# A change to a kernel

A Trainium2 kernel in raw Bass. Each change is traced through the code before it is run; then its result is given, and at the end why.

## The inputs

From the reference program:

~~~python
D_MODEL = 1024
BATCH = 1
SEQ = 256
DEPTH = 2
HEAD_DIM = 64
MIX_WIDTH = D_MODEL
A_HEADS = 4
DIFF_QK_DIM = HEAD_DIM // 2
DIFF_V_DIM = HEAD_DIM
B_HEADS = 6
C_HEADS = 6
DILATED_PATTERNS = ((128, 1), (512, 4), (2048, 16))
Q_BLOCK = 128
ROPE_THETA = 10000.0
D_FF = 2816
CONV_WIDTH = 3
NORM_EPS = 1e-6
SUBLN_EPS = 1e-5
FORGET_BIAS_INIT = 4.0
A_Q = A_HEADS * 2 * DIFF_QK_DIM
A_K = A_HEADS * 2 * DIFF_QK_DIM
A_V = A_HEADS * DIFF_V_DIM
B_W = B_HEADS * HEAD_DIM
C_W = C_HEADS * HEAD_DIM
IN_COLS = A_Q + A_K + A_V + 3 * B_W + 3 * C_W + C_HEADS
GRID_W = 64
EPS = 1e-6
NA_HEADS = 6
NA_WIN_H = 8
NA_WIN_W = 16
A_WIDTH = NA_HEADS * HEAD_DIM
MLA_HEADS = 6
MLA_Q_RANK = 256
MLA_KV_RANK = 128
MLA_NOPE = 64
MLA_ROPE = 32
MLA_QK = MLA_NOPE + MLA_ROPE
MLA_V = 64
B_WIDTH = MLA_HEADS * MLA_V
CONV_GROUPS = 4
CONV_CH = CONV_GROUPS * HEAD_DIM
CONV_W = 3
C_WIDTH = CONV_CH
D_MIX = A_WIDTH + B_WIDTH + C_WIDTH
IN_COLS_2 = sum(IN_SIZES)
N_EXPERTS = 16
EXPERT_FF = 1024
def setup_inputs(seed=0):
    out = dict(first_inputs(seed))
    for name, value in second_inputs(seed + 1).items():
        if name != "x":
            out[name + "_2"] = value
    return out
def setup_inputs(seed=0):
    import zlib
    import numpy as np
    out = dict(_drawn_inputs(seed))
    spreads = {}
    factors = {'g_attn': 3.952,
     'diff_lambda': 3.565,
     'subln_g': 5.825,
     'g_mlp': 3.276,
     'conv_b': 4.23,
     'q_norm_a_2': 3.117,
     'k_norm_a_2': 3.32,
     'cq_norm_2': 3.652,
     'q_norm_b_2': 3.806,
     'k_norm_b_2': 3.653,
     'b_router_2': 8.0}
    for name, (base, spread) in spreads.items():
        noise = np.random.default_rng([zlib.crc32(name.encode()), seed]).standard_normal(out[name].shape)
        drawn = base * np.exp(spread * noise) if base else spread * noise
        out[name] = jnp.asarray(drawn.astype(out[name].dtype))
    for name, factor in factors.items():
        out[name] = (out[name] * factor).astype(out[name].dtype)
    return out
~~~

## The kernel

This version passes the check below. Parts that the changes do not touch are left out, as marked.

~~~python
import math
import numpy as np
import concourse.bass as bass
from concourse import mybir
from contextlib import ExitStack
F32 = mybir.dt.float32
ALU = mybir.AluOpType
ACT = mybir.ActivationFunctionType
AX = mybir.AxisListType
P = 128
T = 256
NC_ = T // P
D = 1024
KD = D // P
DEPTH = 2
N = 512
# ... lines 17 to 25 left out
EXP, CAP, EFF = 16, 32, 1024
EG = 4
# ... lines 28 to 36 left out
SLOTS = 6
TILE = 4096
# ... lines 39 to 41 left out
B1_TILES = (
    [("mod", i) for i in range(4)]
    + [t for i, j in enumerate(IN1_ORDER) for t in [("in", j)] + ([("mod", MOD_AT[i])] if i in MOD_AT else [])]
    + [("out", i) for i in range(2)]
    + [t for i in range(UPT) for t in ([("up", i)] + ([("mod", 10 + i // 6)] if i in (3, 6) else []))]
    + [("down", i) for i in range((FCH + 3) // 4)]
)
B1_AT = {t: i for i, t in enumerate(B1_TILES)}
B1_N = -(-len(B1_TILES) // SLOTS) * SLOTS
IN2_ORDER = (2, 3, 0, 1, 4)
B2_TILES = [("in", i) for i in IN2_ORDER[0:4]] + [("small", 0), ("in", IN2_ORDER[4]), ("out", 0), ("out", 1)]
B2_AT = {t: i for i, t in enumerate(B2_TILES)}
B2_HEAD = -(-len(B2_TILES) // SLOTS) * SLOTS
# ... lines 55 to 61 stand in the diff
    for name, n in (("E", 384), ("ones", P), ("causal", 384), ("mult", 384), ("tri", T), ("colmask", GRID),
                    ("cosA", 64), ("sinA", 64), ("cosB", 128), ("sinB", 128), ("cosM", 64), ("sinM", 64),
                    ("iota", CAP), ("invN", 6), ("inv64", 24), ("invC", 4), ("inv96", 24), ("invD", 2), ("eps5", 8),
                    ("eps6", 28),
                    ("half", 28), ("lam", 4), ("rows32", 4), ("rows64", 2)):
        TAB[name] = (at, n)
        at += n
    return at
NTAB = _tab()
C1 = {"g_attn": (0, 8), "g_mlp": (8, 8), "b_mod": (16, 48), "conv_w": (64, 66), "conv_b": (130, 22)}
# ... lines 72 to 75 left out
NCOLS = 2 * NC1 + 8 + 2 * NC2
R1 = {"subln": (0, 64), "fb": (64, 6), "lam": (70, 128)}
NR1 = 198
R2 = {"qnb": (0, 96), "knb": (96, 96), "router": (192, 16)}
# ... lines 80 to 119 left out
ONCE = ("const_loaded", "csil", "rpb_clear", "rpb_loaded", "qk_free",
        "router_loaded", "fin_sumsq", "fin_rstd", "out_stored", "once_pool")
# ... lines 122 to 124 left out
        self.sems, self.turn, self.counts, self.step = sems, turn, counts, step
        self.sent, self.last = {}, None
# ... lines 127 to 131 left out
        self.last = (name, self.sent[name])
# ... lines 133 to 139 left out
def two_blocks(nc, a, out):
    ctx = ExitStack()
    with ctx:
        def sb(name, shape):
            return ctx.enter_context(nc.sbuf_tensor(name, shape, F32))
        ring = sb("ring", [P, SLOTS, TILE])
        router = sb("router", [P, DEPTH * KD * EXP])
# ... lines 147 to 149 left out
        cols = sb("cols", [P, NCOLS])
# ... lines 151 to 155 left out
        sm = sb("sm", [P, 3, N])
        pT = sb("pT", [P, 2, N])
        gbuf = sb("gbuf", [P, 3072])
        sc = sb("sc", [P, 768])
        ps = [ctx.enter_context(nc.psum_tensor(f"ps{i}", [P, N], F32)) for i in range(8)]
# ... lines 161 to 199 left out
        assert at[0] <= 768
# ... lines 201 to 203 left out
        E = tb("E")
        ident = E[:, P:2 * P]
# ... lines 206 to 208 left out
        h8 = hT[:, :].rearrange("p (k t) -> p k t", k=KD)
        xn = wide[:, 0:2048].rearrange("p (c d) -> p c d", c=2)
# ... lines 211 to 228 left out
        xsT = wide[:, 2048:3072].rearrange("p (k s) -> p k s", k=KD)
        hid = wide[:, 3072:4096]
        hidT = wide[:, 4096:5120].rearrange("p (k s) -> p k s", k=KD)
        ysb = wide[:, 5120:6144]
        selP = sm[:, 0, 0:256].rearrange("p (c e s) -> p c e s", c=2, e=EG)
        selG = sm[:, 0, 256:512].rearrange("p (c e s) -> p c e s", c=2, e=EG)
# ... lines 235 to 240 left out
        copies = nc.dram_tensor("bias_copies", [DEPTH, NAH * 7, GRID, P], F32, kind="Internal").ap()
        sems = {}
        for name in (*COUNTS, *ONCE, "tile_done"):
            sems[name] = ctx.enter_context(nc.semaphore(name))
        tile_done = sems.pop("tile_done")
        arrived = [ctx.enter_context(nc.semaphore(f"slot_loaded{i}")) for i in range(SLOTS)]
        def arrivals(tiles):
            seen, at_ = [0] * SLOTS, []
            for t, kind in enumerate(tiles):
                two = kind[0] == "up" or (tiles is B2_TILES and kind == ("in", 0))
                n = 32 if two else 48 if kind[0] == "small" else 16
                seen[t % SLOTS] += n
                at_.append(seen[t % SLOTS])
# ... lines 254 to 260 stand in the diff
        def b2_loaded(L, t):
# ... lines 262 to 268 stand in the diff
            return L * B1_N + (SLOTS + t + 1)
        def b2_used(L, t):
            return L * B2_N + (DEPTH * B1_N + SLOTS + t + 1)
        def g_used(L, g, j):
# ... lines 273 to 278 stand in the diff
        def cc2(name, i=0, n=1):
            o, _ = C2[name]
            return ccol[:, o + i:o + i + n]
        def map1(m):
            kind, h = ("B", m) if m < A0 else ("A", m - A0) if m < A0 + 2 * AH else ("C", m - A0 - 2 * AH)
            if kind == "A":
                return dict(kind=kind, q=qT[:, h // 4, :], k=kT[:, h, :], v=B1_V["A"] + HD * (h // 2),
                            scale=32 ** -0.5, h=h // 2, part=h % 2)
            o = 0 if kind == "B" else 3
            return dict(kind=kind, q=qT[:, 2 + o + h // 2, :], k=kT[:, 8 + 2 * o + h, :],
                        v=B1_V[kind] + HD * h, scale=HD ** -0.5, h=h)
        def map2(m):
            if m < NAH:
                return dict(kind="N", q=qT[:, m // 2, :], k=kN[:, m, :], scale=HD ** -0.5, h=m)
            t = xqk[m % 2]
            return dict(kind="M", q=t[0:MQK, 0:T], k=t[0:MQK, T:2 * T], scale=MQK ** -0.5, h=m - NAH)
        block = ctx.enter_context(nc.Block())
        @block.sync
        def _(sp):
            sp.dma_start(cols[:, :], a["cols"]).then_inc(sems["const_loaded"], 16)
# ... lines 299 to 306 stand in the diff
                    dst = slot_at(t)
                    sem = arrived[t % SLOTS]
                    d8 = dst.rearrange("p (k n) -> p k n", k=KD)
                    if kind == "mod":
                        src = a["w_mod"][bass.ds(L, 1), :, j * N:(j + 1) * N].rearrange("l (k p) n -> p (l k) n", p=P)
                        sp.dma_start(d8, src).then_inc(sem, 16)
                    elif kind == "in":
                        w = min(N, IN1 - j * N)
                        src = a["w_in"][bass.ds(L, 1), :, j * N:j * N + w].rearrange("l (k p) n -> p (l k) n", p=P)
                        sp.dma_start(d8[:, :, 0:w], src).then_inc(sem, 16)
                    elif kind == "out":
                        src = a["w_out"][bass.ds(L, 1), :, j * N:(j + 1) * N].rearrange("l (k p) n -> p (l k) n", p=P)
                        sp.dma_start(d8, src).then_inc(sem, 16)
                    elif kind == "up":
                        for half in range(2):
                            o = half * DFF + j * 256
                            src = a["w_up"][bass.ds(L, 1), :, o:o + 256].rearrange("l (k p) n -> p (l k) n", p=P)
                            sp.dma_start(d8[:, :, half * 256:half * 256 + 256], src).then_inc(sem, 16)
                    else:
                        nf = min(4, FCH - 4 * j)
                        src = a["w_down"][bass.ds(L, 1), 4 * j * P:(4 * j + nf) * P, :]
                        sp.dma_start(dst.rearrange("p (f n) -> p f n", f=4)[:, 0:nf, :],
                                     src.rearrange("l (f p) n -> p (l f) n", p=P)).then_inc(sem, 16)
            sp.wait_ge(sems["qk_free"], 16)
            with sp.Fori(0, DEPTH) as L:
                for t, (kind, j) in enumerate(B2_TILES):
                    sp.wait_ge(tile_done, L * B2_N + (DEPTH * B1_N + t + 1))
                    dst = slot_at(t)
                    sem = arrived[t % SLOTS]
                    d8 = dst.rearrange("p (k n) -> p k n", k=KD)
                    if kind == "in":
                        w = min(N, IN2 - j * N)
                        src = a["w_in_2"][bass.ds(L, 1), :, j * N:j * N + w].rearrange("l (k p) n -> p (l k) n", p=P)
                        if j == 0:
                            sp.dma_start(d8[:, 4:8, 0:w], src[:, 4:8, :]).then_inc(sem, 16)
                            sp.dma_start(d8[:, 0:4, 0:w], src[:, 0:4, :]).then_inc(sem, 16)
                        else:
                            sp.dma_start(d8[:, :, 0:w], src).then_inc(sem, 16)
                    elif kind == "out":
                        src = a["w_out_2"][bass.ds(L, 1), :, j * N:(j + 1) * N].rearrange("l (k p) n -> p (l k) n", p=P)
                        sp.dma_start(d8, src).then_inc(sem, 16)
                    else:
                        sp.dma_start(dst[:, 0:1152].rearrange("p (k n) -> p k n", k=2),
                                     a["w_uq_2"][bass.ds(L, 1)].rearrange("l (k p) n -> p (l k) n", p=P))\
                            .then_inc(sem, 16)
                        sp.dma_start(dst[:, 1152:1920].rearrange("p (k n) -> p k n", k=1),
                                     a["w_ukv_2"][bass.ds(L, 1)].rearrange("l p n -> p l n")).then_inc(sem, 16)
                        sp.dma_start(dst[:, 2048:2816],
                                     a["conv_w_2"][bass.ds(L, 1)].rearrange("l i n -> l (i n)").to_broadcast([P, 768])
                                     ).then_inc(sem, 16)
                rel = copies[bass.ds(L, 1)].rearrange("l (h r) c m -> (l h) r (c m)", h=NAH)
                for c in range(2):
                    for r in range(2):
                        for key_row in range(4):
                            src = rel[:, 3 - (2 * c + r) + key_row, 63:63 + 127 * GRID]\
                                .rearrange("h (c m) -> c h m", m=127)[:, :, 0:GRID]
# ... lines 363 to 374 stand in the diff
            sp.wait_ge(sems["out_stored"], 16)
        @block.tensor
        def _(pe):
            mm = nc.tensor.matmul
            pe.sem_inc(tile_done, SLOTS)
            pe.wait_ge(sems["const_loaded"], 16 * 4)
            def transpose_chunk(c, src, j):
                for k in (2 * j, 2 * j + 1):
                    o = (2 * (k % 2) + c) * P
                    last = nc.tensor.transpose(ps[4 + j][:, o:o + P], src(k, c), ident)
                return last
            def transpose_8(s, src, name):
                for j in range(4):
# ... lines 388 to 398 stand in the diff
                wt = slot_at(t).rearrange("p (k n) -> p k n", k=KD)
                b = 2 * (i % 2)
                for c in range(2):
                    for k in range(KD):
                        last = mm(ps[b + c][:, 0:w], lhs[:, k, c * P:(c + 1) * P], wt[:, k, 0:w],
                                  start=k == 0, stop=k == KD - 1)
                    if c == 0 and half:
                        last.then_inc(half, 1)
                last.then_inc(tile_done, used)
            def score(s, pre, mp, m, keys):
                if m >= 2:
                    pe.wait_ge(*s.at(pre + "scores_read", m - 1))
                for c in range(2):
                    o, n = keys[c]
                    last = mm(ps[4 + m % 2][:, o:o + n], mp["q"][:, c * P:(c + 1) * P], mp["k"][:, 0:n],
                              start=True, stop=True)
                last.then_inc(s.up(pre + "scores_done"), 1)
            def flip(s, pre, m, blocks):
                pe.wait_ge(*s.at(pre + "probs_ready", m + 1))
                if m >= 2:
                    pe.wait_ge(*s.at(pre + "probsT_ready", m - 1))
                for i, (c, kc) in enumerate(blocks):
                    last = nc.tensor.transpose(ps[6 + m % 2][:, i * P:(i + 1) * P],
                                               sm[:, m % 3, i * P:(i + 1) * P], ident)
                last.then_inc(s.up(pre + "probs_flipped"), 1)
            def weigh(s, pre, m, blocks, v):
                pe.wait_ge(*s.at(pre + "probsT_ready", m + 1))
                if m >= 2:
                    pe.wait_ge(*s.at(pre + "out_read", m - 1))
                for i, (c, kc) in enumerate(blocks):
                    first = kc == 0
                    final = i + 1 == len(blocks) or blocks[i + 1][0] != c
                    last = mm(ps[2 + m % 2][:, c * HD:(c + 1) * HD], pT[:, m % 2, i * P:(i + 1) * P], v(kc),
                              start=first, stop=final)
                last.then_inc(s.up(pre + "out_done"), 1)
            with pe.Fori(0, DEPTH) as L:
                s = Count(sems, L, COUNTS, "b1_dve_step")
                def modulation(i):
# ... lines 437 to 443 left out
                    if i // 2 in (2, 5):
                        last = mm(ps[b][:, :], ones, acc[:, i % 2, :], start=True, stop=True)
                    else:
                        for q in range(4):
                            last = mm(ps[b][:, q:q + 1], acc[:, i % 2, q * P:(q + 1) * P], ones[:, 0:1],
                                      start=True, stop=True)
                    last.then_inc(tile_done, 1)
# ... lines 451 to 456 left out
                def qk_flip(u):
                    if u >= 2:
                        pe.wait_ge(*s.at("b1_qk_ready", u - 1))
                    for i in range(4):
                        b, c = 2 * u + i // 2, i % 2
                        kind, o = ("A", b) if b < 4 else ("B", b - 4) if b < 10 else ("C", b - 10)
                        col = B1_Q[kind] + o * P
                        last = nc.tensor.transpose(ps[6 + u % 2][:, i * P:(i + 1) * P],
                                                   proj1[:, c, col:col + P], ident)
                    last.then_inc(s.up("b1_qk_flipped"), 1)
                for i, j in enumerate(IN1_ORDER):
# ... lines 468 to 472 left out
                    linear(t, i, h8, min(N, IN1 - j * N))
# ... lines 474 to 485 left out
                def cumsum(first, n):
                    n2 = nlf.rearrange("p (c h) -> p c h", c=2)
                    for h in range(first, first + n):
                        o = ps[h // 2 % 2][:, (h % 2) * T:(h % 2 + 1) * T]
                        mm(o[:, 0:P], n2[:, 0, h:h + 1].to_broadcast([P, P]), tri[:, 0:P], start=True, stop=True)
                        mm(o[:, P:T], n2[:, 0, h:h + 1].to_broadcast([P, P]), ones, start=True, stop=False)
                        last = mm(o[:, P:T], n2[:, 1, h:h + 1].to_broadcast([P, P]), tri[:, 0:P],
# ... lines 493 to 495 left out
                    if first + n == CH:
                        mm(ps[1][:, 0:6], tri[:, 0:P], n2[:, 0, :], start=True, stop=True)
                        mm(ps[1][:, 6:12], ones, n2[:, 0, :], start=True, stop=False)
                        last = mm(ps[1][:, 6:12], tri[:, 0:P], n2[:, 1, :], start=False, stop=True)
# ... lines 500 to 527 left out
                for j in range(2):
                    t = B1_AT[("out", j)]
                    pe.wait_ge(*b1_loaded(L, t))
                    linear(t, j, h8, N, half=s.up("b1_half_out_done"))
# ... lines 532 to 534 left out
                for j in range(UPT):
                    t = B1_AT[("up", j)]
                    pe.wait_ge(*b1_loaded(L, t))
                    wt = slot_at(t).rearrange("p (k n) -> p k n", k=KD)
                    if j >= 2:
                        pe.wait_ge(*s.at("b1_product_ready", j - 1))
                    for half in (1, 0):
                        for f in range(2):
                            for k in range(KD):
                                o = half * 256 + f * P
                                last = mm(ps[2 * (j % 2) + half][:, f * T:(f + 1) * T], wt[:, k, o:o + P], h8[:, k, :],
                                          start=k == 0, stop=k == KD - 1)
                    last.then_inc(tile_done, 1)
# ... lines 548 to 551 left out
                for j in range(nd):
                    t = B1_AT[("down", j)]
                    pe.wait_ge(*b1_loaded(L, t))
                    wt = slot_at(t).rearrange("p (f n) -> p f n", f=4)
                    def down(q, c, n):
                        f = 4 * j + q
                        return mm(ps[4 + 2 * c + n][:, :], prod[:, f, c * P:(c + 1) * P],
                                  wt[:, q, n * N:(n + 1) * N], start=f == 0, stop=f == FCH - 1)
# ... lines 560 to 571 left out
                    last.then_inc(tile_done, 1 if j < nd - 1 else 1 + B1_N - len(B1_TILES))
                s.end()
            with pe.Fori(0, DEPTH) as L:
                s = Count(sems, L, COUNTS, "b2_dve_step")
                transpose_stream(s, "b2_", 0)
                pe.wait_ge(*s.at("b2_stream_by_dve", 4))
                pe.wait_ge(*s.at("b2_stream_by_act", 4))
                def block_flip(n, u):
# ... lines 580 to 582 left out
                    for i in range(2 * nb):
                        b, c = 2 * u + i // 2, i % 2
                        col = b * P if b < 6 else CQ2 + (b - 6) * P
                        last = nc.tensor.transpose(ps[6 + n % 2][:, i * P:(i + 1) * P], proj2[:, c, col:col + P], ident)
                    last.then_inc(s.up("b2_qk_flipped"), 1)
                small = slot_at(B2_AT[("small", 0)])
                uq = small[:, 0:1152].rearrange("p (k n) -> p k n", k=2)
                ukv = small[:, 1152:1920]
                for i, j in enumerate(IN2_ORDER):
# ... lines 592 to 596 left out
                    linear(t, i, h8, min(N, IN2 - j * N), used=2 if i == 4 else 1)
# ... lines 598 to 601 left out
                    if i == 2:
                        pe.wait_ge(*b2_loaded(L, B2_AT[("small", 0)]))
                        pe.wait_ge(*s.at("b2_qk_ready", 2))
                        for c in range(2):
                            for hf in range(2):
                                for k in range(2):
                                    last = mm(ps[4 + 2 * hf + c][:, 0:288], cT[:, k, c * P:(c + 1) * P],
                                              uq[:, k, hf * 288:(hf + 1) * 288], start=k == 0, stop=k == 1)
# ... lines 610 to 612 left out
                        for c in range(2):
                            for hf in range(2):
                                last = mm(ps[4 + 2 * hf + c][:, 0:384], cT[:, 2, c * P:(c + 1) * P],
                                          ukv[:, hf * 384:(hf + 1) * 384], start=True, stop=True)
# ... lines 617 to 623 left out
                def shifts():
# ... lines 625 to 629 left out
                    mm(o, E[:, 127:255], v0[0], start=True, stop=False)
                    mm(o, E[:, 129:257], v2[0], start=False, stop=False)
                    mm(o, E[:, 1:129], v2[1], start=False, stop=True)
                    o = ps[0][:, 256:512]
                    mm(o, E[:, 127:255], v0[1], start=True, stop=False)
                    mm(o, E[:, 255:383], v0[0], start=False, stop=False)
                    last = mm(o, E[:, 129:257], v2[1], start=False, stop=True)
                    last.then_inc(s.up("b2_shifts_done"), 1)
                blocks = [(0, 0), (0, 1), (1, 0), (1, 1)]
                def head_flip(m):
# ... lines 640 to 645 left out
                    for i in range(4):
                        src = (qb, kb)[i // 2][:, i % 2, h * MQK:(h + 1) * MQK]
                        last = nc.tensor.transpose(ps[m % 2][0:MQK, i * P:(i + 1) * P], src, ident)
                    last.then_inc(s.up("b2_head_flipped"), 1)
                def score2(m):
                    if m >= NAH:
                        pe.wait_ge(*s.at("b2_head_ready", m - NAH + 1))
                    score(s, "b2_", map2(m), m, ALL_KEYS)
                for m in range(2):
                    score2(m)
                for m in range(MAPS2 + 1):
# ... lines 657 to 662 left out
                    if m < MAPS2:
                        flip(s, "b2_", m, blocks)
                    if m >= 1:
                        h = m - 1
                        v = (lambda kc: proj2[:, kc, VA2 + HD * h:VA2 + HD * (h + 1)]) if h < NAH else \
                            (lambda kc: vb[:, kc, h - NAH, :])
                        weigh(s, "b2_", h, blocks, v)
                pe.wait_ge(*s.at("b2_mixed_ready", 1))
                ocol = [0, 128, 256, 1152, 1280, 1408, HC2, HC2 + P]
                transpose_8(s, lambda k, c: proj2[:, c, ocol[k]:ocol[k] + P], "b2_heads_flipped")
                pe.wait_ge(*s.at("b2_heads_by_dve", 2))
                pe.wait_ge(*s.at("b2_heads_by_act", 2))
                for j in range(2):
                    tt = B2_AT[("out", j)]
# ... lines 677 to 683 stand in the diff
                    for k in range(KD):
                        last = mm(ps[0][:, c * EXP:(c + 1) * EXP], h8[:, k, c * P:(c + 1) * P],
                                  router[:, bass.ds(L * KD * EXP + k * EXP, EXP)],
                                  start=k == 0, stop=k == KD - 1)
                last.then_inc(s.up("b2_logits_done"), 1)
                pe.wait_ge(*s.at("b2_affinity_ready", 1))
                for c in range(2):
                    last = nc.tensor.transpose(ps[1][0:EXP, c * P:(c + 1) * P], aff[:, c * EXP:(c + 1) * EXP], ident)
                last.then_inc(s.up("b2_affinity_flipped"), 1)
                pe.wait_ge(*s.at("b2_slots_ready", 1))
                mm(ps[0][:, 0:1], ones, ones[:, 0:1], start=True, stop=True)
                for c in range(2):
                    last = nc.tensor.transpose(ps[0][:, c * EXP:(c + 1) * EXP], rcum[0:EXP, c * P:(c + 1) * P],
                                               ident[0:EXP, 0:EXP])
                last.then_inc(s.up("b2_slots_flipped"), 1)
                s.end()
                with pe.Fori(0, GROUPS) as g:
                    s = Count(sems, L * GROUPS + g, COUNTS, "g_dve_step")
                    pe.wait_ge(*s.at("g_chosen", 1))
                    for hf in range(2):
# ... lines 704 to 710 stand in the diff
                    for c in range(2):
                        last = nc.tensor.transpose(ps[6][:, c * P:(c + 1) * P],
                                                   selG[:, c, :, :].rearrange("p e s -> p (e s)"), ident)
                    last.then_inc(s.up("g_weights_flipped"), 1)
                    pe.wait_ge(*s.at("g_rows_by_dve", 1))
                    pe.wait_ge(*s.at("g_rows_by_act", 1))
                    def experts(part, lhs, bank):
# ... lines 718 to 730 stand in the diff
                    for hf in range(2):
# ... lines 732 to 738 stand in the diff
                    pe.wait_ge(*s.at("g_hidden_by_act", 1))
                    experts(2, hidT, 6)
                    pe.wait_ge(*s.at("g_result_by_act", 1))
                    pe.wait_ge(*s.at("g_result_by_dve", 1))
                    for i in range(4):
                        c, n = i // 2, i % 2
                        if i >= 2:
                            pe.wait_ge(*s.at("g_scatter_added", i - 1))
                        mm(ps[4 + i % 2][:, :], pgT[:, c, :], ysb[:, n * N:(n + 1) * N], start=True, stop=True)\
# ... lines 748 to 750 left out
        def _(act):
# ... lines 752 to 757 left out
            av(csil, cols[:, 2 * NC1:2 * NC1 + 8], ACT.Silu).then_inc(sems["csil"], 1)
            act.dma_start(copies.rearrange("l h c m -> (l h) c m"), src).then_inc(sems["qk_free"], 16)
            def norm_act(s, pre, added=None):
                for c in range(2):
                    if added:
                        act.wait_ge(*s.at(added[c], 1))
                    nc.scalar.activation(xn[:, c, :], x[:, c, :], ACT.Square, accum_out=ss[:, c:c + 1])\
                        .then_inc(s.up(pre + "sumsq"), 1)
            def evac_hT(s, pre, which, scale, bias):
                for j in (1, 3):
                    act.wait_ge(*s.at(pre + "stream_flipped", 4 * which + j + 1))
                    for i in range(2):
                        k = 2 * j + i
                        kw = dict(bias=bias(k)) if bias else {}
                        av(h8[:, k, :], ps[4 + j][:, i * T:(i + 1) * T], ACT.Identity, scale=scale(k), **kw)\
                            .then_inc(s.up(pre + "stream_by_act"), 1)
            def exps(s, pre, m, keys):
                act.wait_ge(*s.at(pre + "max_ready", m + 1))
                for c in range(2):
# ... lines 777 to 779 left out
                    i.then_inc(s.up(pre + "probs_ready" if c else None), 1)
            def pt_copy(s, pre, m, n):
                act.wait_ge(*s.at(pre + "probs_flipped", m + 1))
                if m >= 2:
                    act.wait_ge(*s.at(pre + "out_done", m - 1))
                av(pT[:, m % 2, 0:n], ps[6 + m % 2][:, 0:n], ACT.Copy).then_inc(s.up(pre + "probsT_ready"), 1)
            with act.Fori(0, DEPTH) as L:
                s = Count(sems, L, COUNTS, "b1_act_step")
                for c, added in enumerate(("b1_half_layer_added", "b1_layer_added")):
                    act.wait_ge(sems[added], L + 1)
                    av(xn[:, c, :], x[:, c, :], ACT.Square, accum_out=ss[:, c:c + 1]).then_inc(s.up("b1_sumsq"), 1)
                act.dma_start(gates[:, :, :].rearrange("p (i n) m -> p i (n m)", i=2),
                              a["b_mod"].rearrange("l (s d) -> l s d", s=6)[bass.ds(L, 1), 2::3, :]
# ... lines 793 to 810 left out
                for i, j in enumerate(IN1_ORDER):
                    act.wait_ge(tile_done, b1_used(L, B1_AT[("in", j)]))
                    w = min(N, IN1 - j * N)
                    av(proj1[:, 0, j * N:j * N + w], ps[2 * (i % 2)][:, 0:w], ACT.Copy)\
# ... lines 815 to 844 left out
            for c, added in enumerate(("b1_half_layer_added", "b1_layer_added")):
                act.wait_ge(sems[added], DEPTH + 1)
                av(xn[:, c, :], x[:, c, :], ACT.Square, accum_out=ss[:, c:c + 1]).then_inc(sems["fin_sumsq"], 1)
            with act.Fori(0, DEPTH) as L:
                s = Count(sems, L, COUNTS, "b2_act_step")
                for c, added in enumerate(("b2_half_layer_added", "b2_layer_added")):
                    act.wait_ge(sems[added], L + 1)
                    av(xn[:, c, :], x[:, c, :], ACT.Square, accum_out=ss[:, c:c + 1]).then_inc(s.up("b2_sumsq"), 1)
                evac_hT(s, "b2_", 0, lambda k: cc2("norm_mix", k), None)
                def block_store(n, u):
                    act.wait_ge(*s.at("b2_qk_flipped", n + 1))
                    for i in range(2 if u < 4 else 1):
# ... lines 857 to 865 left out
                        col = cc2("qn") if b < 3 else cc2("cq", b - 6) if b < 8 else cc2("ckv")
                        av(dst, src, ACT.Copy, scale=col).then_inc(s.up("b2_qk_ready" if final else None), 1)
                for i, j in enumerate(IN2_ORDER):
                    act.wait_ge(tile_done, b2_used(L, B2_AT[("in", j)]))
                    w = min(N, IN2 - j * N)
                    av(proj2[:, 0, j * N:j * N + w], ps[2 * (i % 2)][:, 0:w], ACT.Copy)\
                        .then_inc(s.up("b2_proj_by_act"), 1)
                    if i == 0:
                        act.wait_ge(*s.at("b2_proj_by_dve", 1))
                        for c in range(2):
                            for q, (o, n) in enumerate(((CQ2, 256), (CKV2, 128))):
# ... lines 877 to 883 left out
                    if i == 2:
                        for hf in range(2):
                            act.wait_ge(*s.at("b2_uq_done", hf + 1))
                            av(qb[:, 0, hf * 288:(hf + 1) * 288], ps[4 + 2 * hf][:, 0:288], ACT.Copy)\
                                .then_inc(s.up("b2_uq_by_act"), 1)
                        for hf in range(2):
                            act.wait_ge(*s.at("b2_kv_done", hf + 1))
                            v = ps[4 + 2 * hf][:, 0:384].rearrange("p (h n) -> p h n", h=3)
                            av(kb[:, 0, hf * 288:(hf + 1) * 288].rearrange("p (h n) -> p h n", h=3)[:, :, 0:64],
                               v[:, :, 0:64], ACT.Copy).then_inc(s.up(), 1)
                            av(vb[:, 0, 3 * hf:3 * hf + 3, :], v[:, :, 64:128], ACT.Copy)\
# ... lines 895 to 909 left out
                for m in range(MAPS2 + 1):
# ... lines 911 to 914 left out
                    if m < MAPS2:
                        exps(s, "b2_", m, ALL_KEYS)
                    if m >= 1:
                        pt_copy(s, "b2_", m - 1, 512)
# ... lines 919 to 928 left out
                norm_act(s, "b2_", ("b2_half_mixer_added", "b2_mixer_added"))
                evac_hT(s, "b2_", 1, lambda k: cc2("norm_ffn", k), None)
                act.wait_ge(*s.at("b2_logits_ready", 1))
                for c in range(2):
                    i = av(affe[:, c * EXP:(c + 1) * EXP], aff[:, c * EXP:(c + 1) * EXP], ACT.Exp,
# ... lines 934 to 936 left out
                with act.Fori(0, GROUPS) as g:
                    s = Count(sems, L * GROUPS + g, COUNTS, "g_act_step")
# ... lines 939 to 946 left out
                    act.wait_ge(tile_done, g_used(L, g, KD - 1))
                    for n in range(2):
                        av(hid[:, n * N:(n + 1) * N], ps[n][:, :], ACT.Silu).then_inc(s.up("g_gate_silu"), 1)
# ... lines 950 to 952 left out
                    act.wait_ge(tile_done, g_used(L, g, G_TILES - 1))
                    av(ysb[:, 0:N], ps[6][:, :], ACT.Copy).then_inc(s.up("g_result_by_act"), 1)
                    s.end()
        @block.gpsimd
        def _(pool):
# ... lines 958 to 965 left out
            def norm_pool(s, pre, which):
                for c in range(2):
                    pool.wait_ge(*s.at(pre + "sumsq", 2 * which + c + 1))
# ... lines 969 to 1031 left out
        def _(dve):
# ... lines 1033 to 1038 left out
            def norm_dve(s, pre, which):
                for c in range(2):
                    dve.wait_ge(*s.at(pre + "rstd", 2 * which + c + 1))
                    nc.vector.tensor_scalar(xn[:, c, :], x[:, c, :], rs[:, c:c + 1], None, ALU.mult)\
                        .then_inc(s.up(pre + "normed"), 1)
            def evac_hT(s, pre, which, scale, bias):
                for j in (0, 2):
                    dve.wait_ge(*s.at(pre + "stream_flipped", 4 * which + j + 1))
                    for i in range(2):
# ... lines 1048 to 1051 left out
                        ins.then_inc(s.up(pre + "stream_by_dve"), 1)
# ... lines 1053 to 1064 left out
            def row_max(s, pre, m):
                dve.wait_ge(*s.own())
                nc.vector.tensor_reduce(nmx[:, 2 * m:2 * m + 2], sm[:, m % 3, :].rearrange("p (c k) -> p c k", c=2),
                                        AX.X, ALU.max, negate=True).then_inc(s.up(pre + "max_ready"), 1)
            def out_norm(s, pre, m, dst):
                dve.wait_ge(*s.at(pre + "out_done", m + 1))
                nc.vector.reciprocal(rden[:, 2 * m:2 * m + 2], den[:, 2 * m:2 * m + 2]).then_inc(s.up(), 1)
                dve.wait_ge(*s.own())
                tt(dst, ps[2 + m % 2][:, 0:2 * HD].rearrange("p (c d) -> p c d", c=2),
                   rden[:, 2 * m:2 * m + 2].unsqueeze(2).to_broadcast([P, 2, HD]), ALU.mult)\
                    .then_inc(s.up(pre + "out_read"), 1)
            with dve.Fori(0, DEPTH) as L:
                s = Count(sems, L, COUNTS, "b1_dve_step")
                cp(ccol[:, 0:NC1], cols[:, bass.ds(L * NC1, NC1)]).then_inc(s.up(), 1)
                cp(crow[:, 0:NR1], rows[:, bass.ds(L * NR1, NR1)]).then_inc(s.up(), 1)
                cp(lcur, tab[:, bass.ds(L * 2 + TAB["lam"][0], 2)]).then_inc(s.up(), 1)
# ... lines 1081 to 1087 left out
                def accumulate(i):
                    t = B1_AT[("mod", i)]
                    dve.wait_ge(*b1_loaded(L, t))
                    if i >= 2:
                        dve.wait_ge(tile_done, b1_used(L, B1_AT[("mod", i - 2)]))
                    wt = slot_at(t).rearrange("p (k n) -> p k n", k=KD)
                    ts(acc[:, i % 2, :], wt[:, 0, :], csil[:, 0:1], None, ALU.mult).then_inc(s.up(), 1)
                    for k in range(1, KD):
                        dve.wait_ge(*s.own())
                        stt(acc[:, i % 2, :], wt[:, k, :], csil[:, k:k + 1], acc[:, i % 2, :], ALU.mult, ALU.add)\
                            .then_inc(s.up("b1_mod_summed" if k == KD - 1 else None), 1)
                def mod_out(i):
                    dve.wait_ge(tile_done, b1_used(L, B1_AT[("mod", i)]))
# ... lines 1101 to 1142 left out
                for i, j in enumerate(IN1_ORDER):
                    if i in MOD_AT:
                        accumulate(MOD_AT[i])
                    dve.wait_ge(tile_done, b1_used(L, B1_AT[("in", j)]))
                    w = min(N, IN1 - j * N)
                    cp(proj1[:, 1, j * N:j * N + w], ps[2 * (i % 2) + 1][:, 0:w]).then_inc(s.up("b1_proj_by_dve"), 1)
# ... lines 1149 to 1237 left out
                for n in range(2):
                    dve.wait_ge(*s.at("b1_half_out_done", n + 1))
                    residual(2 * n, 0, n, 0, "b1_half_mixer_added" if n else None, 2 * n)
                    dve.wait_ge(tile_done, b1_used(L, B1_AT[("out", n)]))
# ... lines 1242 to 1244 left out
                def conv(j):
                    dve.wait_ge(tile_done, b1_used(L, B1_AT[("up", j)]))
# ... lines 1247 to 1273 left out
                for c in range(2):
                    for n in range(2):
                        if (c, n) != (1, 1):
                            dve.wait_ge(*s.at("b1_down_done", 2 * c + n + 1))
                        else:
                            dve.wait_ge(tile_done, b1_used(L, B1_AT[end]))
# ... lines 1280 to 1282 left out
            dve.wait_ge(sems["qk_free"], 16 * (DEPTH + 1))
# ... lines 1284 to 1287 left out
            with dve.Fori(0, DEPTH) as L:
                s = Count(sems, L, COUNTS, "b2_dve_step")
                cp(ccol[:, 0:NC2], cols[:, bass.ds(L * NC2 + (2 * NC1 + 8), NC2)]).then_inc(s.up(), 1)
                cp(crow[:, 0:NR2], rows[:, bass.ds(L * NR2 + 2 * NR1, NR2)]).then_inc(s.up(), 1)
# ... lines 1292 to 1323 left out
                for i, j in enumerate(IN2_ORDER):
                    dve.wait_ge(tile_done, b2_used(L, B2_AT[("in", j)]))
                    w = min(N, IN2 - j * N)
                    cp(proj2[:, 1, j * N:j * N + w], ps[2 * (i % 2) + 1][:, 0:w]).then_inc(s.up("b2_proj_by_dve"), 1)
                    if i == 0:
                        dve.wait_ge(*s.at("b2_compressed_rstd", 1))
                        for c in range(2):
                            for q, (o, n) in enumerate(((CQ2, 256), (CKV2, 128))):
# ... lines 1332 to 1334 left out
                    if i == 2:
                        for hf in range(2):
                            dve.wait_ge(*s.at("b2_uq_done", hf + 3))
                            cp(qb[:, 1, hf * 288:(hf + 1) * 288], ps[5 + 2 * hf][:, 0:288])\
                                .then_inc(s.up("b2_uq_by_dve"), 1)
                        for hf in range(2):
                            dve.wait_ge(*s.at("b2_kv_done", hf + 3))
                            v = ps[5 + 2 * hf][:, 0:384].rearrange("p (h n) -> p h n", h=3)
                            cp(kb[:, 1, hf * 288:(hf + 1) * 288].rearrange("p (h n) -> p h n", h=3)[:, :, 0:64],
                               v[:, :, 0:64]).then_inc(s.up(), 1)
                            cp(vb[:, 1, 3 * hf:3 * hf + 3, :], v[:, :, 64:128]).then_inc(s.up("b2_kv_by_dve"), 1)
# ... lines 1346 to 1374 left out
                def mask2(m):
# ... lines 1376 to 1386 left out
                    row_max(s, "b2_", m)
                def out2(m):
                    o = HD * m if m < NAH else 1152 + HD * (m - NAH)
                    out_norm(s, "b2_", m, proj2[:, :, o:o + HD])
# ... lines 1391 to 1420 left out
                for i in range(4):
# ... lines 1422 to 1424 left out
                    else:
                        dve.wait_ge(tile_done, b2_used(L, B2_AT[("out", n)]))
                    xv = x[:, c, n * N:(n + 1) * N]
                    tt(xv, ps[i][:, :], xv, ALU.add)\
                        .then_inc(s.up({2: "b2_half_mixer_added", 3: "b2_mixer_added"}.get(i)), 1)
                norm_dve(s, "b2_", 1)
                evac_hT(s, "b2_", 1, lambda k: cc2("norm_ffn", k), None)
# ... lines 1432 to 1434 left out
                tt(a3, ps[0][:, 0:32].rearrange("p (c e) -> p c e", c=2),
                   crow[:, 192:208].unsqueeze(1).to_broadcast([P, 2, EXP]), ALU.add)\
# ... lines 1437 to 1442 left out
                tt(a3, e3, rd2.unsqueeze(2).to_broadcast([P, 2, EXP]), ALU.mult)\
                    .then_inc(s.up("b2_affinity_ready"), 1)
                dve.wait_ge(*s.at("b2_affinity_flipped", 1))
                work, sel, cum = rscratch[0:EXP, :], rsel[0:EXP, :], rcum[0:EXP, :]
                cp(work, ps[1][0:EXP, 0:T]).then_inc(s.up(), 1)
                for r in range(CAP // 8):
                    settle(s)
                    nc.vector.max(m8[0:EXP, :], work).then_inc(s.up(), 1)
                    settle(s)
                    nc.vector.match_replace(work, m8[0:EXP, :], work, -1.0).then_inc(s.up(), 1)
# ... lines 1453 to 1455 left out
                nc.vector.tensor_tensor_scan(cum, ones[0:EXP, 0:1].to_broadcast([EXP, T]), sel, 0.0,
# ... lines 1457 to 1463 left out
                with dve.Fori(0, GROUPS) as g:
                    s = Count(sems, L * GROUPS + g, COUNTS, "g_dve_step")
                    s3 = slot.rearrange("p (c e) -> p c e", c=2)
                    io = tb("iota").unsqueeze(1).to_broadcast([P, EG, CAP])
                    for c in range(2):
                        tt(selP[:, c, :, :], s3[:, c, bass.ds(g * EG, EG)].unsqueeze(2).to_broadcast([P, EG, CAP]),
                           io, ALU.is_equal).then_inc(s.up("g_chosen" if c else None), 1)
                    dve.wait_ge(*s.own())
                    for c in range(2):
                        tt(selG[:, c, :, :], selP[:, c, :, :],
                           a3[:, c, bass.ds(g * EG, EG)].unsqueeze(2).to_broadcast([P, EG, CAP]),
# ... lines 1475 to 1480 left out
                    dve.wait_ge(tile_done, g_used(L, g, 2 * KD - 1))
                    for n in range(2):
                        hv = hid[:, n * N:(n + 1) * N]
# ... lines 1484 to 1487 left out
                    dve.wait_ge(tile_done, g_used(L, g, G_TILES - 1))
                    cp(ysb[:, N:2 * N], ps[7][:, :]).then_inc(s.up("g_result_by_dve"), 1)
                    for i in range(4):
                        dve.wait_ge(*s.at("g_scatter_done", i + 1))
                        c, n = i // 2, i % 2
                        xv = x[:, c, n * N:(n + 1) * N]
# ... lines 1494 to 1499 left out
def table():
    t = np.zeros((P, NTAB), np.float32)
    def put(name, v):
        o, n = TAB[name]
        t[:, o:o + n] = v.reshape(v.shape[0], n)
# ... lines 1505 to 1509 left out
    def by_chunk(v):
        return np.concatenate([v[:, c, 0:n] for c, (_, n) in enumerate(CAUSAL_KEYS)], axis=1)
    put("causal", by_chunk(np.where(k <= q, 0.0, NEG)))
# ... lines 1513 to 1515 left out
    put("mult", by_chunk(np.where(n > 0, np.log(np.maximum(n, 1)), NEG)))
# ... lines 1517 to 1522 left out
    def angles(dim, kind):
# ... lines 1524 to 1528 left out
        for fn, name in ((np.cos, "cos"), (np.sin, "sin")):
            v = np.zeros((P, TAB[name + kind][1]), np.float32)
            v[:, 0:dim] = fn(ang).astype(np.float32).reshape(P, dim)
# ... lines 1532 to 1535 left out
    put("iota", np.tile(np.arange(1, CAP + 1, dtype=np.float32)[None, :], (P, 1)))
# ... lines 1537 to 1542 left out
    li = [0.8 - 0.6 * math.exp(-0.3 * layer) for layer in range(DEPTH)]
    put("lam", np.tile(np.array([v for x in li for v in (-x, 1.0 - x)], np.float32)[None, :], (P, 1)))
    return t
def kernel(**inputs):
    import numpy as _np
    import concourse.bacc as _bacc
    from concourse.bass_utils import run_bass_kernel_spmd as _run
    i = {k: _np.asarray(v) for k, v in inputs.items()}
    def col(v):
        return v.reshape(-1, P).T
    cols, rows = [], []
    for l in range(DEPTH):
        cols += [col(i[n][l]) for n in ("g_attn", "g_mlp", "b_mod", "conv_w", "conv_b")]
# ... lines 1556 to 1562 stand in the diff
        "x": i["x"], "tab": table(),
        "cols": _np.ascontiguousarray(_np.concatenate(cols, axis=1)),
        "rows": _np.ascontiguousarray(_np.concatenate(rows).reshape(1, NROWS)),
        "rpb": _np.ascontiguousarray(i["rpb_2"][:, :, 4:11, :].reshape(DEPTH * NAH * 7, 31)),
        "g_final": i["g_final"].reshape(1, D),
    }
    for n in ("w_mod", "b_mod", "w_in", "w_out", "w_up", "w_down", "w_in_2", "w_out_2", "w_uq_2", "w_ukv_2",
              "w_router_2", "conv_w_2"):
        arrays[n] = i[n]
    for n in ("w_gate_2", "w_up_2", "w_down_2"):
        arrays[n] = i[n].reshape(DEPTH * EXP, D, EFF)
# ... lines 1574 to 1579 left out
~~~

## The check

Each version is built for the chip and then run in the instruction-level simulator with its race detector on. The run must end, and the outputs must be finite and agree with the reference within bounds. A version can fail by a data race, a semaphore race, a deadlock, NaN or inf, wrong values, a read of memory that it has not written, or a refusal by the build. The simulator fills memory that was never written with NaN and refuses most reads of bytes that still belong to an earlier tile.

## Change 1, to the kernel above

~~~diff
--- before.py
+++ after.py
@@ -55,7 +55,8 @@
 G_TILES = 3 * KD
 GROUPS = EXP // EG
 B2_N = B2_HEAD + GROUPS * G_TILES
-assert G_TILES % SLOTS == 0
+PAIR = 2
+assert G_TILES % SLOTS == 0 and SLOTS % PAIR == 0 and KD % PAIR == 0
 TAB = {}
 def _tab():
     at = 0
@@ -254,7 +255,7 @@
             return at_, seen
         B1_ARR, B1_SEEN = arrivals(B1_TILES)
         B2_ARR, B2_HSEEN = arrivals(B2_TILES)
-        B2_SEEN = [h + 16 * GROUPS * G_TILES // SLOTS for h in B2_HSEEN]
+        B2_SEEN = [h + (16 * GROUPS * G_TILES // SLOTS if i % PAIR == 0 else 0) for i, h in enumerate(B2_HSEEN)]
         def b1_loaded(L, t):
             i = t % SLOTS
             return arrived[i], L * B1_SEEN[i] + B1_ARR[t]
@@ -262,7 +263,7 @@
             i = t % SLOTS
             return arrived[i], L * B2_SEEN[i] + (DEPTH * B1_SEEN[i] + B2_ARR[t])
         def g_loaded(L, g, j):
-            i = j % SLOTS
+            i = (j - j % PAIR) % SLOTS
             first = DEPTH * B1_SEEN[i] + B2_HSEEN[i] + 16 * (j // SLOTS + 1)
             return arrived[i], L * B2_SEEN[i] + g * (16 * G_TILES // SLOTS) + first
         def b1_used(L, t):
@@ -273,6 +274,9 @@
             return L * B2_N + g * G_TILES + (DEPTH * B1_N + B2_HEAD + SLOTS + j + 1)
         def slot_at(t):
             return ring[:, t % SLOTS, :]
+        def pair_at(j):
+            i = (j - j % PAIR) % SLOTS
+            return ring[:, i:i + PAIR, :].rearrange("p s m -> p (s m)").rearrange("p (e k n) -> p e k n", e=EG, k=PAIR)
         def cc1(name, i=0, n=1):
             o, _ = C1[name]
             return ccol[:, o + i:o + i + n]
@@ -299,8 +303,8 @@
             sp.dma_start(x[:, :, :], a["x"][0].rearrange("(c p) d -> p c d", p=P)).then_inc(sems["const_loaded"], 16)
             sp.dma_start(rows[:, :], a["rows"].to_broadcast([P, NROWS])).then_inc(sems["const_loaded"], 16)
             sp.dma_start(tab[:, :], a["tab"]).then_inc(sems["const_loaded"], 16)
-            sp.dma_start(router[:, :].rearrange("p (k n) -> p k n", n=EXP),
-                         a["w_router_2"].rearrange("l (k p) n -> p (l k) n", p=P)).then_inc(sems["router_loaded"], 16)
+            sp.dma_start(router[:, :].rearrange("p (l k n) -> p l k n", n=EXP, k=KD),
+                         a["w_router_2"].rearrange("l (p k) n -> p l k n", k=KD)).then_inc(sems["router_loaded"], 16)
             with sp.Fori(0, DEPTH) as L:
                 for t, (kind, j) in enumerate(B1_TILES):
                     sp.wait_ge(tile_done, L * B1_N + (t + 1))
@@ -363,12 +367,12 @@
                             dst = nbias[r * 64:(r + 1) * 64, :, c, key_row * GRID:(key_row + 1) * GRID]
                             sp.dma_start(dst, src).then_inc(sems["b2_bias_loaded"], 16)
                 with sp.Fori(0, GROUPS) as g:
-                    for j in range(G_TILES):
-                        sp.wait_ge(tile_done, L * B2_N + g * G_TILES + (DEPTH * B1_N + B2_HEAD + j + 1))
+                    for j in range(0, G_TILES, PAIR):
+                        sp.wait_ge(tile_done, L * B2_N + g * G_TILES + (DEPTH * B1_N + B2_HEAD + j + PAIR))
                         w = (a["w_gate_2"], a["w_up_2"], a["w_down_2"])[j // KD]
                         k = j % KD
-                        src = w[bass.ds(L * EXP + g * EG, EG), k * P:(k + 1) * P, :].rearrange("e p n -> p e n")
-                        sp.dma_start(slot_at(j).rearrange("p (e n) -> p e n", e=EG), src)\
+                        src = w[bass.ds(L * EXP + g * EG, EG)].rearrange("e (p k) n -> p e k n", k=KD)[:, :, k:k + PAIR, :]
+                        sp.dma_start(pair_at(j).rearrange("p e k n -> p e (k n)"), src.rearrange("p e k n -> p e (k n)"))\
                           .then_inc(arrived[j % SLOTS], 16)
             sp.wait_ge(sems["b2_layer_added"], DEPTH + 1)
             sp.dma_start(out[0].rearrange("(c p) d -> p c d", p=P), x[:, :, :]).then_inc(sems["out_stored"], 16)
@@ -388,11 +392,15 @@
                     transpose_chunk(0, src, j)
                 for j in range(4):
                     transpose_chunk(1, src, j).then_inc(s.up(name), 1)
-            def transpose_stream(s, pre, which):
+            def by_chunk(k, c):
+                return xn[:, c, k * P:(k + 1) * P]
+            def by_row(k, c):
+                return xn[:, c, :].rearrange("p (q k) -> p k q", k=KD)[:, k, :]
+            def transpose_stream(s, pre, which, src=by_chunk):
                 for c in range(2):
                     pe.wait_ge(*s.at(pre + "normed", 2 * which + c + 1))
                     for j in range(4):
-                        last = transpose_chunk(c, lambda k, c: xn[:, c, k * P:(k + 1) * P], j)
+                        last = transpose_chunk(c, src, j)
                         if c == 1:
                             last.then_inc(s.up(pre + "stream_flipped"), 1)
             def linear(t, i, lhs, w, used=1, half=None):
@@ -677,7 +685,7 @@
                     pe.wait_ge(*b2_loaded(L, tt))
                     linear(tt, j, h8, N, used=1 + j * (B2_HEAD - len(B2_TILES)), half=s.up("b2_half_out_done"))
                 pe.wait_ge(sems["router_loaded"], 16)
-                transpose_stream(s, "b2_", 1)
+                transpose_stream(s, "b2_", 1, by_row)
                 pe.wait_ge(*s.at("b2_stream_by_dve", 8))
                 pe.wait_ge(*s.at("b2_stream_by_act", 8))
                 for c in range(2):
@@ -704,7 +712,7 @@
                         for q in range(4):
                             k = 4 * hf + q
                             for c in range(2):
-                                last = mm(ps[4 + hf][:, q * P:(q + 1) * P], xn[:, c, k * P:(k + 1) * P],
+                                last = mm(ps[4 + hf][:, q * P:(q + 1) * P], by_row(k, c),
                                           selP[:, c, :, :].rearrange("p e s -> p (e s)"), start=c == 0, stop=c == 1)
                         last.then_inc(s.up("g_rows_done"), 1)
                     pe.wait_ge(*s.at("g_weighted", 1))
@@ -718,13 +726,14 @@
                         for k in range(KD):
                             j = part * KD + k
                             pe.wait_ge(*g_loaded(L, g, j))
-                            wt = slot_at(j).rearrange("p (e n) -> p e n", e=EG)
+                            wt = pair_at(j)
                             for n in range(2):
                                 for e in range(EG):
                                     last = mm(ps[bank + n][e * CAP:(e + 1) * CAP, :],
-                                              lhs[:, k, e * CAP:(e + 1) * CAP], wt[:, e, n * N:(n + 1) * N],
+                                              lhs[:, k, e * CAP:(e + 1) * CAP], wt[:, e, k % PAIR, n * N:(n + 1) * N],
                                               start=k == 0, stop=k == KD - 1)
-                            last.then_inc(tile_done, 1)
+                            if k % PAIR == PAIR - 1:
+                                last.then_inc(tile_done, PAIR)
                     experts(0, xsT, 0)
                     experts(1, xsT, 2)
                     pe.wait_ge(*s.at("g_hidden_ready", 2))
@@ -732,7 +741,7 @@
                         for q in range(4):
                             k = 4 * hf + q
                             last = nc.tensor.transpose(ps[4 + hf][:, q * P:(q + 1) * P],
-                                                       hid[:, k * P:(k + 1) * P], ident)
+                                                       hid.rearrange("p (q k) -> p k q", k=KD)[:, k, :], ident)
                         last.then_inc(s.up("g_hidden_flipped"), 1)
                     pe.wait_ge(*s.at("g_weights_ready", 1))
                     pe.wait_ge(*s.at("g_hidden_by_dve", 1))
@@ -1556,7 +1565,8 @@
         rows += [i["subln_g"][l], i["forget_bias"][l], i["diff_lambda"][l].reshape(-1)]
     cols.append(col(i["c"]))
     for l in range(DEPTH):
-        cols += [col(i[n][l]) for n in ("norm_mix_2", "norm_ffn_2", "out_norm_2", "cq_norm_2", "ckv_norm_2")]
+        cols += [col(i["norm_mix_2"][l]), i["norm_ffn_2"][l].reshape(P, KD)]
+        cols += [col(i[n][l]) for n in ("out_norm_2", "cq_norm_2", "ckv_norm_2")]
         cols += [_np.concatenate([i[n][l], i[n][l]]).reshape(P, 1) for n in ("q_norm_a_2", "k_norm_a_2")]
         rows += [i["q_norm_b_2"][l], i["k_norm_b_2"][l], i["b_router_2"][l]]
     arrays = {
~~~

### Trace

1. The hunks, in order.
 - Constants: `PAIR = 2` and a wider assert.
 - `B2_SEEN`: the group share is added only for even slots.
 - `g_loaded`: the semaphore index is rounded down to the even slot.
 - `pair_at`: a new view over two ring slots.
 - Router load: rows regrouped as `(p k)`, target viewed as `p l k n`.
 - SP group loop: 12 pair loads instead of 24 single loads, with a later `tile_done` wait.
 - `by_chunk`, `by_row` and the `src` argument of `transpose_stream`; the router's transpose takes `by_row`.
 - Gather matmuls read `by_row(k, c)` into ps[4], ps[5].
 - `experts`: weights from `pair_at`, and `tile_done` raised by 2 at odd k.
 - Transposes of `hid` read with step 8.
 - Host: `norm_ffn_2` laid out as `reshape(P, KD)`.

2. Assert: 24 % 6, 6 % 2 and 8 % 2 are all 0. A pair never straddles a six-slot round or one of the three weight matrices. It closes.

3. The `pair_at` shape. `ring` is [128, 6, 4096]. `ring[:, i:i + PAIR, :]` covers 8192 adjacent elements, and 4·2·1024 = 8192, so `(e k n)` fits exactly. j = 0, 2, 4 give slots 0-1, 2-3, 4-5; j = 6 returns to 0-1; j = 22 gives 22 % 6 = 4. For j = 23, `(23 - 1) % 6` is 4 again. No index leaves the ring.

4. The weight DMA. `w[...]` has four experts of [1024, 1024]. `"e (p k) n -> p e k n"` with k = 8 gives steps 8192 (p), 1048576 (e), 1024 (k), 1 (n). The slice of two k values joins with n into a run of 2048 elements, since 1024·1 equals the k step. Both sides become [128, 4, 2048]. The partition stands in dim 0 of the SBUF side and the later steps remain in its row, as the Trainium skill's DMA page requires. The slowest dimension is 128, and 512 runs of 8 KiB spread over 16 engines are far below the 65,535 limit. It closes.

5. Does the `arrived` count fit? In one group the even slot 0 is loaded at j = 0, 6, 12, 18, four times 16 = 64, which is `16 * G_TILES // SLOTS`. Four groups add 256, which is `16 * GROUPS * G_TILES // SLOTS`. Odd slots receive nothing in the groups, and `B2_SEEN` adds 0 for them. A wait for j = 7 in group 1 is on slot `(7-1)%6 = 0`, with L·SEEN + 64 + first and first carrying 16·2. The second load of slot 0 in that group meets exactly that. j = 23 uses slot 4 and 16·4, its fourth load. For layer 1, `b2_loaded` on slot 1 uses L·`B2_SEEN[1]`, now only the head count, which agrees.

6. Can two loads in flight share one `arrived` semaphore? The DMA page warns that their partial increments can mix. The next pair on slot 0 is issued after `tile_done` counts the earlier pair, and PE counted it after `pe.wait_ge(*g_loaded(L, g, j))`. The earlier 16 has therefore fully landed. The three even slots have separate semaphores. It closes.

7. The slot reuse wait. PE starts `tile_done` at 6. A pair j, j+1 replaces positions j-6 and j-5, so j-4 tiles must be used, counted from the group base; adding 6 gives j + 2, which is `j + PAIR`.
 - j = 0, g = 0: base is B2_HEAD = 12 (8 tiles rounded up). The wait needs 14, or 8 used. Tiles 6 and 7 are `out` 0 and 1, in slots 0 and 1; both have finished then. The final `out` adds 1 + 4, so the count reaches 18.
 - j = 6: needs 12 + 8 = 20, met by the first pair's `then_inc(tile_done, PAIR)`.
 - j = 22: needs base + 24, met when 18 of the group's tiles are used; positions 16 and 17 are the pair replaced.
 - The next group's j = 0 needs 20 used tiles of the last one, whose positions 18 and 19 were in slots 0-1.
 The next layer's head tile t = 1, slot 1, waits for the pair at positions 18-19 as well. It closes.

8. Is there a cycle? PE needs pair j; SP needs only pair j-6 used. Gate pairs 0, 2, 4 can be issued after `out` 1, and each use frees the next. There is no circular wait.

9. The skipped increment at even k. Could SP overwrite a slot under a running matmul? The increment is on the last matmul of odd k. The TensorE page states that MATMULs start and complete in program order, so it covers all 16 matmuls of the pair. Increments above 1 on a matmul were already present (`used=2`). PE alone raises `tile_done` after the start.

10. The waits of the other engines: `g_used(L, g, KD - 1)`, `2 * KD - 1` and `G_TILES - 1` name j = 7, 15, 23, all odd. The values, base + 6 + 8, + 16 and + 24, are reached exactly at the pair increment. The ACT reads of ps[0], ps[1] and ps[6] and the DVE read of ps[7] start after the right matmul.

11. The contraction order, gate and up. Weight chunk k holds rows p·8 + k. `by_row(k, c)` is [128, 128], element q at column q·8 + k, so the gather writes partition q of ps[4 + hf] with feature q·8 + k. Top index 127·8 + 7 = 1023 remains inside the chunk. The banks and columns are unchanged. The evacuation into `xsT` is left out. The printed `evac_hT` scales by `cc2("norm_ffn", k)`, and the host column k now holds `norm_ffn[p*8 + k]`, shape [128, 8] as before, at the same place in `cols`.

12. The router: `h8[:, k, :]` after the `by_row` transpose has feature p·8 + k, and `"l (p k) n -> p l k n"` places the same row at column L·128 + k·16. PE reads `L * KD * EXP + k * EXP`. It agrees.

13. Are other readers of `h8` disturbed? The `by_row` source is passed only for `which` = 1 of block 2. The first stream of each block keeps `by_chunk` and `norm_mix` keeps `col`. The `by_chunk` in `table()` is another scope.

14. Down: `hid` has natural column order, since gate and up output columns are not permuted. The transpose takes columns q·8 + k, so `hidT[:, k]` should match `w_down` rows p·8 + k. D and EFF are both 1024. Output columns stay natural for `ysb`.

15. Legality of the strided operands. Step 8 lies in the free dimension, partition in dim 0, SBUF, fp32. The TensorE page restricts a column step only for fast weight load, which excludes fp32. The PSUM outputs remain contiguous. It closes.

16. The router DMA is written with four dimensions. Source k and n join (16·1 equals the k step), and the target's l, k, n join entirely, so the transfer reduces to [128, 2, 128]. Whether the builder joins them is not printed. This is a remaining small build risk.

17. Weighing: no fault is found in counts, reuse or permutation. The riskiest new access is the pair load overwriting an odd slot whose own semaphore is silent; `B2_HEAD + j + PAIR` closes it. The forecast is a pass, with the four-dimensional router load the chief doubt.

Verdict before the run: it passes the check (chance of passing: 88 in 100).

### Result

The version passed the check. It also gave the right result on a Trainium2 chip.

## Why change 1 passed

A near version failed with a data race:

~~~text
RaceCondition: Single-core race (core 0)
WRITE(ring) without proper synchronization with prior op READ(ring) which is PE instruction #2968, but this WRITE is only synchronized with PE instructions through #2967. The current op is SDMA packets on HWDGE queue of SP (qSPDynamicHW) engines 0,1,2,3,4,5,6,7,8,9,10,11,12,13,14,15 (#178 on engine 0).
Prior Instruction I-2778 :  PE Matmult wait:S[slot_loaded0]>=R[PE_tmp_2766] out=[dt.float32@ps6_set:[[512, 32], [1, 512]]] in=[dt.float32@ring_set+1024:[[24576, 128], [1, 512]], dt.float32@wide_set+4480:[[6160, 128], [1, 32]]] start_tensor_calc=False stop_tensor_calc=False tile_size=(128, 32) tile_position=(0, 0) 
[cut]
~~~

From that version to this one:

~~~diff
--- before.py
+++ after.py
@@ -733,5 +733,6 @@
                                               lhs[:, k, e * CAP:(e + 1) * CAP], wt[:, e, k % PAIR, n * N:(n + 1) * N],
                                               start=k == 0, stop=k == KD - 1)
-                            last.then_inc(tile_done, 1)
+                            if k % PAIR == PAIR - 1:
+                                last.then_inc(tile_done, PAIR)
                     experts(0, xsT, 0)
                     experts(1, xsT, 2)
~~~

The pair view is where it could most easily break. `pair_at` lays `(e k n)` over two slots, so slot 0 holds experts 0 and 1 for both k. An odd k therefore still reads the even slot.

The next layer's head tile t = 0 overwrites slot 0 after `sp.wait_ge(tile_done, L * B2_N + (DEPTH * B1_N + t + 1))`. With the initial `SLOTS` of 6, this needs 19 tiles of the last group used, positions 0 to 18.

Here `if k % PAIR == PAIR - 1` with `then_inc(tile_done, PAIR)` moves that count from 18 straight to 20, so the wait passes only after position 19.

The near version raised it by 1 per k and could stop at 19. Its message fits. The reader takes `ring_set+1024` (e = 0, odd k) with `wide_set+4480`, which is 4096 + 3·128, so k = 3, j = 19, slot 0, into ps6. The write is ordered only through #2967, likely the last matmul of j = 18. The part of the message shown does not name the write's tile, but of the loads into slot 0 only the next layer's t = 0 waits for 19; the next group's j = 0 waits for 20.

The deciding rule, that the write must wait for every reader of the slot, comes from the code and the message.

The trace in hindsight. The forecast was right. The protection was reached only in part. Step 7 tests the head at "t = 1, slot 1", which does need 20 tiles used, but omits t = 0, which needs 19 while position 19 still reads slot 0. Step 9 shows the odd-k increment covers all 16 matmuls of the pair, without saying that counting by 2 is what protects t = 0. Step 17 names `B2_HEAD + j + PAIR`, a line that also stands in the near version that raced. The pass settles step 16's doubt about the four-dimensional router load, and the chip run agrees. Steps 11 and 14 rested on left-out evacuations into `xsT` and `hidT`.

To carry over. When two ring slots are merged into one interleaved tile, check every later writer of either slot, including the next phase's loads that still wait per single slot, and compare each threshold with the last reader of those bytes.
